# A change to a kernel

A Trainium2 kernel in raw Bass. Each change is traced through the code before it is run; then its result is given, and at the end why.

## The inputs

From the reference program:

~~~python
D_MODEL = 1024
BATCH = 1
SEQ = 256
DEPTH = 2
N_MIXERS = 2
POOL_WINDOWS = (2, 4, 8, 16)
N_POOL_GROUPS = len(POOL_WINDOWS)
POOL_GROUP_DIM = D_MODEL // N_POOL_GROUPS
HEAD_DIM = 64
N_HEADS = D_MODEL // HEAD_DIM
DIL_CONFIGS = ((128, 1), (512, 4), (2048, 16))
N_DIL_GROUPS = len(DIL_CONFIGS)
ATTN_WIDTH = N_HEADS * HEAD_DIM
QKV_WIDTH = N_DIL_GROUPS * 3 * ATTN_WIDTH
D_FF = 2816
MACARON_WEIGHT = 0.5
ALPHA = (2.0 * DEPTH) ** 0.25
BETA = (8.0 * DEPTH) ** -0.25
LN_EPS = 1e-5
MASK_VALUE = -1e30
CTX_LEN = 256
GRID_W = 64
EPS = 1e-6
N_MOD = 9
FNET_GROUPS = 4
FNET_GROUP_DIM = 128
FNET_DIM = FNET_GROUPS * FNET_GROUP_DIM
NA_HEADS = 8
NA_HEAD_DIM = 64
NA_DIM = NA_HEADS * NA_HEAD_DIM
NA_KH = 8
NA_KW = 16
AB_IN_DIM = FNET_DIM + 3 * NA_DIM
AB_OUT_DIM = FNET_DIM + NA_DIM
MLA_HEADS = 8
MLA_NOPE = 128
MLA_ROPE = 64
MLA_V = 128
MLA_Q_RANK = 384
MLA_KV_RANK = 128
MLA_IN_DIM = MLA_Q_RANK + MLA_KV_RANK + MLA_ROPE
ROPE_BASE = 10000.0
Q_BLOCK = 128
def setup_inputs(seed=0):
    out = dict(first_inputs(seed))
    for name, value in second_inputs(seed + 1).items():
        if name != "x":
            out[name + "_2"] = value
    return out
def setup_inputs(seed=0):
    import zlib
    import numpy as np
    out = dict(_drawn_inputs(seed))
    spreads = {}
    factors = {'norm_g_2': 8.0,
     'ab_rpb_2': 8.0,
     'mla_g_q_2': 8.0,
     'mla_g_kv_2': 24.094,
     'final_g_2': 7.884}
    for name, (base, spread) in spreads.items():
        noise = np.random.default_rng([zlib.crc32(name.encode()), seed]).standard_normal(out[name].shape)
        drawn = base * np.exp(spread * noise) if base else spread * noise
        out[name] = jnp.asarray(drawn.astype(out[name].dtype))
    for name, factor in factors.items():
        out[name] = (out[name] * factor).astype(out[name].dtype)
    return out
~~~

## The kernel

This version passes the check below. Parts that the changes do not touch are left out, as marked.

~~~python
from contextlib import ExitStack
import numpy as np
import concourse.bass as bass
from concourse import mybir
F32 = mybir.dt.float32
F32R = mybir.dt.float32r
ALU = mybir.AluOpType
ACT = mybir.ActivationFunctionType
AX_X = mybir.AxisListType.X
P = 128
S = 256
D = 1024
DC = D // P
F = 2816
FC = F // P
DEPTH = 2
# ... lines 17 to 22 left out
NA_HEADS = 8
# ... lines 24 to 29 left out
GRID_W = 64
GRID_H = S // GRID_W
RPB_H, RPB_W = 15, 31
UNIT = 2048
RAW_SLOTS = 4
SPLIT_SLOTS = 3
H_CHUNKS = 24
FAR = 1e32
class Engine:
    def __init__(self, sem):
        self.sem, self.count, self.queue, self.seen = sem, 0, [], {}
    def wait(self, *marks):
        for mark in marks:
            if isinstance(mark, list):
                self.wait(*mark)
            elif mark is not None and self.seen.get(mark[0].name, 0) < mark[1]:
                self.seen[mark[0].name] = mark[1]
                self.queue.append(lambda e, m=mark: e.wait_ge(m[0], m[1]))
    def run(self, op, *marks):
        self.wait(*marks)
        self.count += 1
        self.queue.append(lambda e: op(e).then_inc(self.sem, 1))
        return (self.sem, self.count)
    def quiet(self, op, *marks):
        self.wait(*marks)
        self.queue.append(op)
    def dma(self, out, in_, slot, *marks):
        self.wait(*marks)
        slot[1] += 16
        self.queue.append(lambda e: e.dma_start(out, in_).then_inc(slot[0], 16))
        return (slot[0], slot[1])
# ... lines 61 to 63 left out
def build_program(nc, a, out):
    with ExitStack() as ctx:
        place = [nc.sbuf_base + (-nc.sbuf_base) % 64]
        def at(name, shape, dtype, offset):
# ... lines 68 to 77 left out
        m["in_hi"] = sb("in_hi", [P, DC, 2 * S], F32R)
        m["in_lo"] = sb("in_lo", [P, DC, 2 * S], F32R)
# ... lines 80 to 84 left out
        m["hi"] = [sb(f"hi{i}", [P, UNIT], F32R) for i in range(SPLIT_SLOTS)]
        m["lo"] = [sb(f"lo{i}", [P, UNIT], F32R) for i in range(SPLIT_SLOTS)]
# ... lines 87 to 89 left out
        m["const"] = sb("const", [P, 2048])
        m["ident"] = sb("ident", [P, P])
        m["mean_w"] = sb("mean_w", [P, P])
        m["stat"] = sb("stat", [P, 4, 2 * S])
        m["cols"] = sb("cols", [P, 512])
# ... lines 95 to 98 left out
        m["rpb"] = sb("rpb", [NA_HEADS * RPB_H, P])
        m["ada_acc"] = sb("ada_acc", [P, 2, 512])
        m["ones"] = sb("ones", [P, 1])
        m["banks"] = [ctx.enter_context(nc.psum_tensor(f"bank{i}", [P, 512], F32)) for i in range(8)]
# ... lines 103 to 108 left out
        plan = []
        Program(nc, a, out, m, sems, plan, True).emit()
        program = Program(nc, a, out, m, sems, plan, False)
# ... lines 112 to 118 left out
class Program:
    def __init__(self, nc, a, out, m, sems, plan, dry):
        self.nc, self.a, self.out, self.m, self.plan, self.dry = nc, a, out, m, plan, dry
        self.pe, self.act, self.dve, self.pool, self.sync = (
            Engine(sems[n]) for n in ("pe", "act", "dve", "pool", "sync"))
        self.slot = {n: [sems[n], 0] for n in sems}
        self.loaded = self.at = self.split = self.taken = 0
        self.raw_landed, self.raw_read, self.hi_done, self.lo_done, self.used = {}, {}, {}, {}, {}
        self.next_bank, self.bank_free = 0, [None] * 8
        self.ada_halves = [(layer, n, half) for layer in range(DEPTH) for n in range(N_MOD * D // 512)
                           for half in range(2)]
        self.ada_period, self.ada_ticks = 3, 0
        self.ada_done, self.ada_summed, self.mod_ready = {}, None, [None] * DEPTH
        self.x_ready = [None] * (2 * DC)
        self.in_ready = []
        self.norm, self.norm_chunk_read = None, {}
        self.norm_added, self.norm_sum = {}, {}
        self.norming = None
        self.in_read = None
        self.h_read = None
        self.tmp_read = []
        self.stat_read = []
    def load_unit(self, i):
        parts = self.plan[i][0]
        for first, src in parts:
            n = src.shape[1] * src.shape[2]
# ... lines 145 to 150 stand in the diff
        before = self.used[j - SPLIT_SLOTS] if j >= SPLIT_SLOTS else None
        self.hi_done[j] = self.act.run(
            lambda e: e.activation(hi[:, 0:n], raw[:, 0:n], ACT.Copy), self.raw_landed[i], before)
        self.lo_done[j] = self.dve.run(
            lambda e: e.tensor_tensor(lo[:, 0:n], raw[:, 0:n], hi[:, 0:n].bitcast(F32), ALU.subtract),
            self.raw_landed[i], self.hi_done[j], before)
# ... lines 157 to 165 stand in the diff
                self.split_unit(self.at, self.split)
                self.split += 1
            self.at += 1
    def weights(self, src, parts=None, ahead=SPLIT_SLOTS):
        A, B = src.shape[1], src.shape[2]
        assert A * B <= UNIT and src.shape[0] == P
        j = self.taken
        self.taken += 1
        if self.dry:
            self.plan.append((parts or [(0, src)], A, B, None))
        else:
            self.split_until(j + ahead)
            self.pe.wait(self.hi_done[j], self.lo_done[j])
        s = j % SPLIT_SLOTS
        hi, lo = (self.m[k][s][:, 0:A * B].rearrange("p (a b) -> p a b", a=A) for k in ("hi", "lo"))
        return j, hi, lo
    def bank(self):
# ... lines 183 to 185 left out
        self.pe.wait(self.bank_free[b])
        self.bank_free[b] = "held"
# ... lines 188 to 191 left out
    def mm3(self, out, w, x, start, stop, mark=False):
# ... lines 193 to 195 left out
    def transpose(self, out, in_, mark=False):
        n = in_.shape[0]
        op = lambda e: e.transpose(out, in_, self.m["ident"][0:n, 0:n])
        return self.pe.run(op) if mark else self.pe.quiet(op)
    def project(self, w_dram, n_out, x, N, evacuate, backwards=False):
        K = w_dram.shape[0] // P
        view = w_dram.rearrange("(k p) n -> p k n", p=P)
        width = min(2 * P, n_out)
        for c0 in sorted(range(0, n_out, width), reverse=backwards):
            if self.norming and N == 2 * S:
                unit, hi, lo = self.weights(view[:, :, c0:c0 + width], ahead=SPLIT_SLOTS - 1)
                taken = self.start_product(unit, hi, lo)
            else:
                unit, hi, lo = self.weights(view[:, :, c0:c0 + width])
                taken = self.product(unit, hi, lo, width, K, x, N, self.advance if self.norming else None)
            for i, (b, ps, mark) in enumerate(taken):
                evacuate(c0 // P + i, b, ps, mark)
        return mark
    def project_gated(self, w_dram, layer, slot):
        x, x0, x1 = (self.stage_in(t0, n) for t0, n in ((0, 2 * S), (0, S), (S, S)))
        view = w_dram.rearrange("(k p) n -> p k n", p=P)
        residual = self.add_gated(layer, slot, (0, 1))
# ... lines 218 to 220 left out
        unit, hi, lo = self.weights(view[:, :, D - 2 * P:])
        for s in (0, 1):
            residual = self.add_gated(layer, slot, (s,))
# ... lines 224 to 233 left out
    def accumulate(self, hi, lo, taken, K, x, t0, n, midway=None):
# ... lines 235 to 245 left out
    def product(self, unit, hi, lo, width, K, x, N, midway=None):
        taken = self.open_banks(width)
        marks = self.accumulate(hi, lo, taken, K, x, 0, N, midway)
        self.used[unit] = marks[-1]
        return [(t[2], t[3], mark) for t, mark in zip(taken, marks)]
    def start_product(self, unit, hi, lo):
        taken = self.open_banks(2 * P)
        self.accumulate(hi, lo, taken, DC, self.stage_in(0, S), 0, S, self.advance)
        marks = self.accumulate(hi, lo, taken, DC, self.stage_in(S, S), S, S)
# ... lines 255 to 258 left out
        self.advance()
    def advance(self):
        if next(self.norming, "over") == "over":
            self.norming = None
    def stage_in(self, lo_t, n):
        hi, lo = self.m["in_hi"], self.m["in_lo"]
        streams = range(lo_t // S, (lo_t + n) // S)
        def chunk(k):
            ready = self.in_ready[k]
            self.pe.wait([ready[s] for s in streams] if isinstance(ready, dict) else ready)
# ... lines 269 to 319 stand in the diff
        for d in range(DC):
# ... lines 321 to 336 stand in the diff
            return
        layer, n, half = self.ada_halves.pop(0)
        if self.dry:
            view = self.a["ada_w_2"][layer].rearrange("(k p) n -> p k n", p=P)
            src = view[:, 4 * half:4 * half + 4, 512 * n:512 * n + 512]
            self.plan.append(([(0, src)], 4, 512, (layer, n, half)))
        if half:
            self.ada_sum(layer, n)
    def ada_products(self, i, layer, n, half):
        m, acc = self.m, self.m["ada_acc"]
        raw = m["raw"][i % RAW_SLOTS][:, :].rearrange("p (k n) -> p k n", k=4)
        added = {c: self.ada_done.get((layer, n, 0)) for c in range(2)}
        for k in range(4):
            for c in range(2):
                o, w, factor = acc[:, c, :], raw[:, k, :], m["c_silu"][:, 4 * half + k, c:c + 1]
                if half == k == 0:
                    op = lambda e, o=o, w=w, f=factor: e.tensor_scalar(o, w, f, None, ALU.mult)
                else:
                    op = lambda e, o=o, w=w, f=factor: e.scalar_tensor_tensor(o, w, f, o, ALU.mult, ALU.add)
                mark = added[c] = self.dve.run(op, self.raw_landed[i], self.c_ready, self.ada_summed,
                                               added.get(c))
        self.raw_read[i] = self.ada_done[layer, n, half] = mark
    def ada_sum(self, layer, n):
        m, acc = self.m, self.m["ada_acc"]
        self.pe.wait(self.ada_done.get((layer, n, 1)), self.mean_ready)
        b, ps = self.bank()
        for j in range(4):
            for c in range(2):
                mark = self.mm(ps[:, 2 * j + c:2 * j + c + 1], acc[:, c, j * P:(j + 1) * P],
                               m["ones"][:, 0:1], mark=j == 3 and c == 1)
        self.ada_summed = mark
        bias = self.col[f"ada_b_2.{layer}"] + 4 * n
        bias = m["cols"][:, bias:bias + 4][:, :, None].broadcast_to([P, 4, 2])
        done = self.dve.run(lambda e: e.tensor_tensor(
# ... lines 371 to 377 stand in the diff
        gate, up = (w.rearrange("(k p) n -> p k n", p=P) for w in (w_gate, w_up))
        down = w_down.rearrange("(f p) n -> p f n", p=P)
        h_hi, h_lo = (m[k][:, :].rearrange("p (f t) -> p f t", t=N) for k in ("h_hi", "h_lo"))
        room = H_CHUNKS * S // N
        groups = [(0, FC)] if FC <= room else [(0, room), (room, FC)]
        gates = m["stat"]
        split_h = []
        for first, last in groups:
            h_ready = {}
            for f0 in range(first, last, 2):
                products = start(gate[:, :, 0:2 * P], up[:, :, 0:2 * P]) if start and f0 == 0 else []
                for w in (gate, up)[len(products):]:
                    if self.norming:
                        unit, hi, lo = self.weights(w[:, :, 0:2 * P], ahead=SPLIT_SLOTS - 1)
                        products.append(self.start_product(unit, hi, lo))
                        continue
                    unit, hi, lo = self.weights(w[:, :, f0 * P:f0 * P + 2 * P])
# ... lines 395 to 398 left out
                for f in (f0, f0 + 1):
# ... lines 400 to 402 left out
                    dh, dl = h_hi[:, f - first, :], h_lo[:, f - first, :]
                    slot_read = split_h[-2:-1] if len(split_h) > 1 else self.stat_read
                    silu = act.run(lambda e, s=s, g=g: e.activation(s, g[:, 0:N], ACT.Silu), g_mark,
                                   slot_read)
                    self.bank_free[bg] = silu
                    prod = dve.run(lambda e, s=s, u=u, o=h32: e.scalar_tensor_tensor(
                        o, s, 0.5, u[:, 0:N], ALU.mult, ALU.mult), silu, u_mark, slot_read)
                    self.bank_free[bu] = prod
                    hi_w = act.run(lambda e, o=dh, i=h32: e.activation(o, i, ACT.Copy), prod, self.h_read)
                    lo_w = dve.run(lambda e, o=dl, i=h32, h=dh: e.tensor_tensor(
                        o, i, h.bitcast(F32), ALU.subtract), hi_w, self.h_read)
                    split_h.append(lo_w)
                    h_ready[f] = [hi_w, lo_w]
                if extra and f0 == 4:
                    extra()
# ... lines 418 to 431 stand in the diff
                            mark = self.mm3(taken[d][1][:, 0:N],
                                            (hi[:, f - f0, d * P:d * P + P], lo[:, f - f0, d * P:d * P + P]),
                                            (h_hi[:, f - first, :], h_lo[:, f - first, :]),
                                            f == first, f == last - 1, mark=f == f1 - 1)
                        if f1 == last:
# ... lines 437 to 443 stand in the diff
                         for i, (f0, f1) in enumerate(parts)]
                for s in (0, 1):
                    taken = [self.bank(), self.bank()]
                    for (f0, f1), (unit, hi, lo) in zip(parts, units):
                        for d in range(2):
                            for f in range(f0, f1):
                                mark = self.mm3(
                                    taken[d][1][:, 0:S],
                                    (hi[:, f - f0, d * P:d * P + P], lo[:, f - f0, d * P:d * P + P]),
                                    [h[:, f - first, s * S:s * S + S] for h in (h_hi, h_lo)],
                                    f == first, f == last - 1, mark=f == f1 - 1)
                            if f1 == last:
                                b, ps = taken[d]
                                self.bank_free[b] = residual(by_stream + d, ps, mark, True, (s,))
                        if s == 1:
                            self.used[unit] = mark
                            if f0 == parts[0][0]:
# ... lines 461 to 463 left out
    def add_scaled(self, t0):
        def residual(d, ps, mark, last=True):
            x = self.m["x"][:, d, t0:t0 + S]
            done = self.dve.run(lambda e: e.scalar_tensor_tensor(
                x, x, ALPHA, ps[:, 0:S], ALU.mult, ALU.add), mark, self.x_ready[d])
            self.x_ready[d] = done
            self.feed_norm(d)
            return done
        return residual
    def add_gated(self, layer, slot, streams):
        def residual(d, ps, mark, last=True, part=streams):
            for s in part:
                x = self.m["x"][:, d, s * S:s * S + S]
                gate = self.m["mod"][:, layer, slot * DC + d, s:s + 1]
                p = ps[:, (s - part[0]) * S:(s - part[0] + 1) * S]
                done = self.dve.run(lambda e, x=x, g=gate, p=p: e.scalar_tensor_tensor(
# ... lines 480 to 487 left out
    def feed_norm(self, d, streams=(0,)):
        m, act, dve = self.m, self.act, self.dve
        kind, all_streams, _ = self.norm
        t0, N = streams[0] * S, S * len(streams)
# ... lines 492 to 502 left out
        elif d:
            total = tmp[:, 0, S:2 * S]
            first = x[:, 0, :] if d == 1 else total
# ... lines 506 to 513 left out
    def mean_of(self, stream, total):
        b, ps = self.bank()
        self.pe.wait(self.norm_added[stream], self.mean_ready)
        mark = self.mm(ps[:, 0:S], self.m["mean_w"][:, :], total, mark=True)
        self.norm_sum[stream] = (b, ps, mark)
        self.norm_chunk_read = {}
    def inv_root(self, b, ps, N, mark, factor, eps, silu_next=False, t0=0, meanwhile=None):
# ... lines 521 to 524 left out
        self.bank_free[b] = var
# ... lines 526 to 534 left out
    def layer_norm(self, index, permuted=False, split=True, meanwhile=None):
# ... lines 536 to 539 left out
        b, ps, mark = self.norm_sum[0]
        b2, ps2 = self.bank()
        step = 2
        for r0 in range(0, DC, step):
            r = slice(r0, r0 + step)
            mean = ps[:, 0:S][:, None, :].broadcast_to([P, step, S])
# ... lines 546 to 548 left out
            pe.wait(sq)
# ... lines 550 to 552 left out
        self.bank_free[b] = sub
# ... lines 554 to 558 left out
        low_parts = []
        for d in range(DC):
# ... lines 561 to 570 left out
            high = None
            if split:
                high = act.run(lambda e, hi=hi, c=c_, g=gain, b=bias: e.activation(
# ... lines 574 to 589 left out
        self.stat_read = [normed]
        self.tmp_read = [full, high, normed]
# ... lines 592 to 603 left out
    def rms_chunks(self, layer, shift, s, chunks, ready, *marks):
        m, act, dve = self.m, self.act, self.dve
        tmp = m["tmp"][:, :].rearrange("p (d t) -> p d t", d=DC)
        tok = slice(s * S, s * S + S)
        y = m["stat"][:, 1, tok]
        high = {}
# ... lines 610 to 614 left out
        for d in chunks:
            x, o, hi = (v[:, d, tok] for v in (m["x"], tmp, m["in_hi"]))
            g, sh = m["gain"][:, d, s:s + 1], m["mod"][:, layer, shift * DC + d, s:s + 1]
            scaled = dve.run(lambda e, o=o, x=x, g=g: e.scalar_tensor_tensor(
# ... lines 619 to 625 left out
    def rms_both(self, layer, i, shift, scale):
# ... lines 627 to 631 left out
        b, ps, mark0 = self.norm_sum[0]
# ... lines 633 to 635 left out
        self.in_ready = ready
# ... lines 637 to 639 left out
        b, ps, mark1 = self.norm_sum[1]
# ... lines 641 to 643 left out
        done = self.rms_chunks(layer, shift, 1, range(DC), ready, root1, mark1)
        self.stat_read = self.tmp_read = [done]
    def rms_mod(self, layer, i, shift, scale, s=0, silu_next=True):
        gained = self.rms_gain(layer, i, scale)
        b, ps, mark = self.norm_sum[s]
        y, root = self.inv_root(b, ps, S, mark, 1.0, RMS_EPS, silu_next=silu_next, t0=s * S)
        if not isinstance(self.in_ready[0], dict):
            self.in_ready = [{} for _ in range(DC)]
        done = self.rms_chunks(layer, shift, s, range(DC), self.in_ready, root, mark, gained)
        self.stat_read = self.tmp_read = [done]
    def pool_mixer(self):
        m, act, dve, pe, a = self.m, self.act, self.dve, self.pe, self.a
        PAD, W = 8, S + 16
        padded = m["tmp"][:, 0:DC * W].rearrange("p (d t) -> p d t", d=DC)
        sums = m["tmp"][:, DC * W:DC * W + 4 * W].rearrange("p (i d t) -> p i d t", i=2, d=2)
# ... lines 659 to 679 stand in the diff
                step = dve.run(lambda e, d=dst, s=src, n=n, h=half: e.tensor_tensor(
                    d, s[:, :, 0:n], s[:, :, h:h + n], ALU.add), step, u_ready[2 * g + 1])
                src, half = sums[:, i % 2], half * 2
# ... lines 683 to 698 stand in the diff
        for e_ in reversed(range(DC)):
            g, j = e_ // 2, (e_ % 2) * P
            pe.wait(mixed_ready[g])
            b, ps = self.bank()
            for c in range(2):
                k = 2 * g + c
                mark = self.mm3(ps[:, 0:S], (whi[:, k, j:j + P], wlo[:, k, j:j + P]),
                                (h_hi[:, k, :], h_lo[:, k, :]), c == 0, c == 1, mark=c == 1)
            t = m["stat"][:, 2 + e_ % 2, 0:S]
            scale = m["cols"][:, self.col["pool_scale"] + e_:][:, 0:1]
            hi, lo = h_hi[:, DC + e_, :], h_lo[:, DC + e_, :]
            scaled = act.run(lambda e, t=t, ps=ps, s=scale: e.activation(t, ps[:, 0:S], ACT.Copy, scale=s),
                             mark, prev[0], y_ready.get(e_ + 2), self.cols_ready)
            self.bank_free[b] = scaled
            high = act.run(lambda e, hi=hi, t=t: e.activation(hi, t, ACT.Copy), scaled)
            y_ready[e_] = dve.run(lambda e, lo=lo, t=t, hi=hi: e.tensor_tensor(
                lo, t, hi.bitcast(F32), ALU.subtract), high)
        self.used[unit] = mark
        self.stat_read = [y_ready[0]]
        residual = self.add_scaled(0)
        def add(d, b, ps, mark):
            self.bank_free[b] = residual(d, ps, mark)
        def y(k):
            pe.wait(y_ready[k])
            return h_hi[:, DC + k, :], h_lo[:, DC + k, :]
        self.h_read = self.project(a["pool_w_out"][0], D, y, S, add)
    def attend(self, items):
# ... lines 726 to 729 left out
        for step in range(n_items + 2):
            if step < n_items:
# ... lines 732 to 738 left out
                if it["bias"]:
                    ready = it["bias"](p, ps, [s["scores"], slot_free])
                    self.bank_free[b] = ready
                    src = p
                else:
                    ready, src = s["scores"], ps[:, 0:n]
# ... lines 745 to 751 left out
            if 1 <= step <= n_items:
# ... lines 753 to 757 left out
                pe.wait(s["exp"])
# ... lines 759 to 765 left out
            if step >= 2:
# ... lines 767 to 769 left out
                total, inv = (m["soft"][:, i, (step - 2) % 4:(step - 2) % 4 + 1] for i in (2, 3))
                b, ps = self.bank()
                pe.wait(s["back"], it.get("ready"))
# ... lines 773 to 777 left out
                done = dve.run(lambda e, o=it["o"], ps=ps, w=it["width"], inv=inv: e.tensor_scalar(
# ... lines 779 to 781 left out
    def turn_rows(self, rows, n_tiles, chunk0, n_chunks, ready):
        m, act, dve, pe = self.m, self.act, self.dve, self.pe
        N = n_tiles * P
        pe.wait(ready)
        marks = []
        for c in range(n_chunks):
# ... lines 788 to 792 left out
            high = act.run(lambda e, hi=hi, ps=ps: e.activation(hi, ps[:, 0:N], ACT.Copy), mark,
                           self.in_read)
            low = dve.run(lambda e, lo=lo, ps=ps, hi=hi: e.tensor_tensor(
# ... lines 796 to 798 left out
        self.tmp_read = [mark]
        return marks
    def value_rows(self, w_dram, x, n_tiles, dst):
# ... lines 802 to 805 left out
        done = []
        for c0 in range(0, n, width):
            unit, hi, lo = self.weights(view[:, :, c0:c0 + width])
            for t in range(n_tiles):
                b, ps = self.bank()
                for k in range(K):
                    xh, xl = x(k)
                    tok = slice(t * P, (t + 1) * P)
# ... lines 814 to 823 left out
    def dilated_mixer(self):
# ... lines 825 to 830 left out
        rows = m["tmp"][:, 0:2048].rearrange("p (t n) -> p t n", t=2)
# ... lines 832 to 834 left out
        for hq in range(HEADS // 4):
# ... lines 836 to 841 left out
            for g in range(DIL_GROUPS):
                for which, dst, factor in ((0, qT, HEAD ** -0.5), (1, kT, 1.0)):
                    def keep(c, b, ps, mark, g=g, dst=dst, factor=factor):
                        done = act.run(lambda e: e.activation(dst[:, g, c, :], ps[:, 0:S], ACT.Copy,
                                                              scale=factor), mark, self.h_read)
                        self.bank_free[b] = done
                        ready.append(done)
# ... lines 849 to 855 left out
            pe.wait(*ready)
            for h in range(4):
                for t in range(2):
# ... lines 859 to 873 left out
                    items.append(dict(
# ... lines 875 to 877 left out
                        o=rows[:, t, (hq * 4 + h) * HEAD:(hq * 4 + h + 1) * HEAD]))
            done, summed[hq % 2] = self.attend(items)
            self.tmp_read = [summed[hq % 2]]
        self.h_read = summed[(HEADS // 4 - 1) % 2]
        turned = self.turn_rows(lambda t: rows[:, t, :], 2, 0, DC, done)
        residual = self.add_scaled(0)
        tmp = m["stat"]
        def add(d, b, ps, mark):
            t = tmp[:, d % 2, 0:S]
            natural = ps[:, 0:S].rearrange("p (a b c) -> p c b a", a=4, b=4)
            copied = act.run(lambda e: e.activation(t.rearrange("p (c b a) -> p c b a", a=4, b=4), natural,
                                                    ACT.Copy), mark, self.x_ready[max(d - 2, 0)],
                             self.stat_read)
            self.bank_free[b] = copied
            residual(d, t, copied)
        self.in_ready = turned
        self.in_read = self.project(a["attn_w_out"][0], D, self.stage_in(0, S), S, add)
# ... lines 895 to 906 stand in the diff
    def na_bias_loads(self):
        bias = self.m["work"][:, 8192:8192 + 4096].rearrange("p (h t n) -> p h t n", h=NA_HEADS, t=2)
        self.na_bias, scratch, free = bias, self.a["scratch"], self.h_read
        self.sync.wait(self.rpb_stored)
        for h in range(NA_HEADS):
            for qr in range(GRID_H):
                row = h * RPB_H + RPB_H // 2 - qr
                src = bass.AP(scratch.tensor, row * GRID_W * P + GRID_W - 1,
                              [[P - 1, GRID_W], [GRID_W * P, GRID_H], [1, GRID_W]])
                p0 = (qr % 2) * GRID_W
                dst = bias[p0:p0 + GRID_W, h, qr // 2, :].rearrange("p (r c) -> p r c", r=GRID_H)
                self.na_bias_landed = self.sync.dma(dst, src, self.slot["bias"], free)
# ... lines 919 to 926 left out
    def fourier_na_mixer(self, layer):
        m, act, dve, pe, a = self.m, self.act, self.dve, self.pe, self.a
        w_in = a["ab_w_in_2"][0]
        N = 2 * S
# ... lines 931 to 935 left out
        def keeper(name, dst, factor=1.0):
            def keep(c, b, ps, mark):
                ready[name] = act.run(lambda e: e.activation(dst[:, c, :], ps[:, 0:N], ACT.Copy,
                                                             scale=factor), mark, self.h_read)
                self.bank_free[b] = ready[name]
# ... lines 941 to 945 left out
        pe.wait(ready["u"], self.const_tables)
# ... lines 947 to 957 left out
        v_done, self.in_read = self.value_rows(w_in[:, 1536:2048], x, 4, lambda t: v[:, t, :])
        next(bias_loads)
        turned = []
        pe.wait(spec_ready)
        for g in range(4):
# ... lines 963 to 968 left out
            high = act.run(lambda e, hi=hi, ps=ps: e.activation(hi, ps[:, 0:N], ACT.Copy), mark, self.in_read)
            low = dve.run(lambda e, lo=lo, ps=ps, hi=hi: e.tensor_tensor(
# ... lines 971 to 973 left out
        self.tmp_read = [mark]
        self.mask_na_bias()
        rows = m["tmp"][:, 0:2048].rearrange("p (t n) -> p t n", t=4)
        pe.wait(ready["q"], ready["k"], v_done)
# ... lines 978 to 993 left out
        done, summed = self.attend(items)
        self.h_read = summed
        turned += self.turn_rows(lambda t: rows[:, t, :], 4, 4, 4, done)
        self.in_ready = turned
        self.project_gated(a["ab_w_out_2"][0], layer, 5)
    def mla_mixer(self, layer):
        m, act, dve, pe, a = self.m, self.act, self.dve, self.pe, self.a
        N = 2 * S
# ... lines 1002 to 1005 left out
        tmp, work = m["tmp"], m["work"]
# ... lines 1007 to 1034 left out
        self.in_read = self.project(w_in[:, 512:576], 64, xk, N, keep_kr)
        pe.wait(ready["kr"], tables)
        b1, both = self.bank()
# ... lines 1038 to 1040 left out
        r0 = dve.run(lambda e: e.tensor_tensor(spare[:, 0:S], other[:, 0:S], sin, ALU.mult), m2, h_free, tables)
        self.bank_free[b2] = r0
        r1 = dve.run(lambda e: e.tensor_copy(kr[:, S:N], both[:, S:N]), m1, m2)
        r2 = dve.run(lambda e: e.tensor_tensor(kr[:, 0:S], both[:, 0:S], cos, ALU.mult))
        self.bank_free[b1] = r2
        kr_done = dve.run(lambda e: e.tensor_tensor(kr[:, 0:S], kr[:, 0:S], spare[:, 0:S], ALU.add), r0, r2)
        sq = m["tmp"][:, 1536:2560]
        def latent_norm(chunks, n, width, gain, his, los, marks):
            b, ps = self.bank()
            for d, c in enumerate(chunks):
                q = work[:, 7680 + d * n:7680 + (d + 1) * n]
                s = act.run(lambda e, q=q, c=c: e.activation(q, c, ACT.Square), marks[d], h_free)
                pe.wait(s)
# ... lines 1054 to 1065 left out
        kv_ready, mark = latent_norm([ckv], N, P, self.col["mla_g_kv_2"], [ckv_hi], [ckv_lo], [ready["kv"]])
        h_free = [h_free, mark]
        q_ready, mark = latent_norm([cq[:, c, :] for c in range(3)], S, Q_RANK, self.col["mla_g_q_2"],
                                    [cq_hi[:, c, :] for c in range(3)], [cq_lo[:, c, :] for c in range(3)],
                                    [ready[c] for c in range(3)])
        self.h_read = [h_free, mark]
        w_uq = a["mla_w_uq_2"][0].rearrange("(k p) n -> p k n", p=P)
        pe.wait(q_ready)
        for j in range(MLA_HEADS // 2):
            cols = w_uq[:, :, j * 384:(j + 1) * 384]
# ... lines 1076 to 1078 left out
            for part in range(3):
# ... lines 1080 to 1088 left out
                else:
# ... lines 1090 to 1092 left out
                    pe.wait(c1)
# ... lines 1094 to 1101 left out
        unit, hi, lo = self.weights(a["mla_w_uk_2"][0].rearrange("(k p) n -> p k n", p=P))
        pe.wait(kv_ready)
# ... lines 1104 to 1110 left out
        v_done, mark = self.value_rows(a["mla_w_uv_2"][0], lambda k: (ckv_hi, ckv_lo), 4,
                                       lambda t: v[:, t, :])
        self.tmp_read = [mark, kv_ready, q_ready]
        rows = m["tmp"][:, 0:2048].rearrange("p (t n) -> p t n", t=2)
        pe.wait(q_done, kn_done, v_done, kr_done)
# ... lines 1116 to 1127 left out
        done, summed = self.attend(items)
        self.h_read = summed
        turned = self.turn_rows(lambda t: rows[:, t, :], 2, 0, DC, done)
        residual = self.add_gated(layer, 5, (0,))
        def add(d, b, ps, mark):
            self.bank_free[b] = residual(d, ps, mark)
        self.in_ready = turned
        self.in_read = self.project(a["mla_w_o_2"][0], D, self.stage_in(0, S), S, add)
    def finish(self):
        m, dve, act, pe = self.m, self.dve, self.act, self.pe
        b, ps, mark = self.norm_sum[0]
        y, root = self.inv_root(b, ps, S, mark, 1.0, RMS_EPS)
        g0 = self.col["final_g_2"]
        rows = m["work"][:, 0:2048].rearrange("p (t n) -> p t n", t=2)
        out = self.out.rearrange("b (t p) d -> p (b t) d", p=P)
        for d in range(DC):
            x, g = m["x"][:, d, 0:S], m["cols"][:, g0 + d:g0 + d + 1]
            n = dve.run(lambda e, x=x, g=g: e.scalar_tensor_tensor(x, x, g, y, ALU.mult, ALU.mult), root)
            pe.wait(n)
# ... lines 1147 to 1149 left out
            o = rows[:, :, d * P:(d + 1) * P]
            done = act.run(lambda e, o=o, ps=ps: e.activation(
                o, ps[:, 0:S].rearrange("p (t n) -> p t n", t=2), ACT.Copy), mark, self.h_read)
            self.bank_free[b] = done
        self.sync.wait(self.sync.dma(out, rows, self.slot["out"], done))
    def emit(self):
        a = self.a
        self.setup()
        both = (0, 1)
        for i in range(DEPTH):
            w = [a[f"ffn1_w_{k}"][i] for k in ("gate", "up", "down")]
            extra = None
            if i == 0:
# ... lines 1163 to 1179 stand in the diff
        for layer in range(DEPTH):
            last = layer == DEPTH - 1
            w = [a[f"ffn_w_{k}_2"][layer, 0] for k in ("gate", "up", "down")]
            self.norm_of("rms", both, self.rms_both(layer, 1, 3, 4))
            self.ffn(*w, 2 * S, self.add_gated(layer, 2, both),
                     start=self.first_products if layer == 0 else None)
            if last:
                self.norm_of("rms")
                self.mla_mixer(layer)
                self.rms_mod(layer, 2, 6, 7)
                self.norm_of("rms")
            else:
                self.norm_of("rms", both, self.rms_both(layer, 2, 6, 7))
                self.fourier_na_mixer(layer)
                self.const_read = [self.h_read, self.dve_mark()]
# ... lines 1195 to 1199 left out
    def first_context_norm(self):
# ... lines 1201 to 1206 left out
    def first_products(self, gate, up):
        norm = self.norm
        latents, context = self.stage_in(0, S), self.stage_in(S, S)
        units, banks, products = [], [], []
# ... lines 1211 to 1220 left out
        for (unit, hi, lo), taken in zip(units, banks):
# ... lines 1222 to 1229 left out
def tables():
# ... lines 1231 to 1234 left out
        lo, hi = np.clip(t - w // 2, 0, S), np.clip(t + w // 2, 0, S)
# ... lines 1236 to 1240 left out
    d0 = np.where(dist <= 64, dist, FAR)
# ... lines 1242 to 1245 left out
        tiles.append(np.concatenate([d0[r], d1[r, r], d2[r, r]], axis=1))
# ... lines 1247 to 1252 left out
    col = t % GRID_W
# ... lines 1254 to 1257 left out
    inv = (10000.0 ** (-np.arange(0, 32, 2, dtype=f32) / f32(32))).astype(f32)
# ... lines 1259 to 1282 left out
def build(nc, shapes):
# ... lines 1284 to 1286 left out
    a["scratch"] = nc.dram_tensor("rpb_rows", (NA_HEADS * RPB_H, GRID_W, P), F32, kind="Internal").ap()
# ... lines 1288 to 1304 left out
~~~

## The check

Each version is built for the chip and then run in the instruction-level simulator with its race detector on. The run must end, and the outputs must be finite and agree with the reference within bounds. A version can fail by a data race, a semaphore race, a deadlock, NaN or inf, wrong values, a read of memory that it has not written, or a refusal by the build. The simulator fills memory that was never written with NaN and refuses most reads of bytes that still belong to an earlier tile. The race detector takes semaphore waits and drains, with what follows from them, as order. Queue order serves between TensorE's matmuls and transposes, except in the row-tile case below; on another engine it does not order a compute instruction's write after an earlier compute instruction's read, whatever the distance. It also counts as data races, when nothing orders them, two engines on one PSUM bank and 32-partition quadrant, reads included; two matmuls from different row tiles of one tiling mode into one bank and quadrant; and two Pool instructions in which different Q7 cores both read or both write the same 16 partitions, the cores being counted from each operand's start partition. A wait on an engine's compute instruction covers its earlier compute instructions. Most reads of SBUF or PSUM bytes last written under another tensor's name are refused, padding included.

## Change 1, to the kernel above

~~~diff
--- before.py
+++ after.py
@@ -145,6 +145,10 @@
             dst = self.m["raw"][i % RAW_SLOTS][:, first:first + n].rearrange("p (a b) -> p a b", b=src.shape[2])
             self.raw_landed[i] = self.sync.dma(dst, src, self.slot[f"raw{i % RAW_SLOTS}"],
                                                self.raw_read.get(i - RAW_SLOTS))
+    def load_until(self, end):
+        while self.loaded < min(end, len(self.plan)):
+            self.load_unit(self.loaded)
+            self.loaded += 1
     def split_unit(self, i, j):
         n, s = self.plan[i][1] * self.plan[i][2], j % SPLIT_SLOTS
         raw, hi, lo = self.m["raw"][i % RAW_SLOTS], self.m["hi"][s], self.m["lo"][s]
@@ -157,9 +161,7 @@
         self.raw_read[i] = [self.hi_done[j], self.lo_done[j]]
     def split_until(self, end):
         while not self.dry and self.split < end and self.at < len(self.plan):
-            while self.loaded < min(self.at + RAW_SLOTS, len(self.plan)):
-                self.load_unit(self.loaded)
-                self.loaded += 1
+            self.load_until(self.at + RAW_SLOTS)
             if self.plan[self.at][3]:
                 self.ada_products(self.at, *self.plan[self.at][3])
             else:
@@ -269,51 +271,51 @@
             return hi[:, k, lo_t:lo_t + n], lo[:, k, lo_t:lo_t + n]
         return chunk
     def setup(self):
-        m, a, act, dve, pe, sync, pool = self.m, self.a, self.act, self.dve, self.pe, self.sync, self.pool
+        m, a, dve, pe, sync = self.m, self.a, self.dve, self.pe, self.sync
         tok = m["tmp"][:, :].rearrange("p (s t d) -> p s t d", s=2, t=2)
+        x_in = sync.dma(tok[:, 0, :, :], a["x"].rearrange("b (t p) d -> p (b t) d", p=P), self.slot["tokens"])
         consts = sync.dma(m["ident"][:, :], a["k_ident"], self.slot["consts"])
-        x_in = sync.dma(tok[:, 0, :, :], a["x"].rearrange("b (t p) d -> p (b t) d", p=P), self.slot["tokens"])
-        mean = dve.run(lambda e: e.memset(m["mean_w"][:, :], 1.0 / D))
-        mean = dve.run(lambda e: e.memset(m["ones"][:, :], 1.0))
-        rows = m["work"]
-        plan = [
+        self.load_until(RAW_SLOTS)
+        self.row_plan = [
             [(0, "ln_gain", 48), (48, "ln_bias", 48)],
             [(0, "norm_g_2", 48), (48, "pool_scale", 8), (56, "final_g_2", 8), (64, "mla_g_q_2", 3),
              (67, "mla_g_kv_2", 1), (68, "c_2", 8), (76, "c_ctx_2", 8)],
             [(0, "ada_b_2.0", 72)],
             [(0, "ada_b_2.1", 72)],
         ]
-        n_rows, landed = [], None
-        for g, parts in enumerate(plan):
+        self.col = {}
+        for g, parts in enumerate(self.row_plan):
             for r0, name, n in parts:
-                src = a[name]
-                landed = act.dma(rows[r0:r0 + n, g * P:(g + 1) * P], src, self.slot["rows"])
-            n_rows.append(r0 + n)
-        self.context_landed = act.dma(tok[:, 1, :, :], a["ctx_2"].rearrange("b (t p) d -> p (b t) d", p=P),
-                                      self.slot["context"])
-        self.const_tables = act.dma(m["const"][:, :], a["k_block1"], self.slot["table"])
+                self.rows_landed = sync.dma(m["stat"][r0:r0 + n, 3, g * P:(g + 1) * P], a[name],
+                                            self.slot["rows"])
+                self.col[name] = g * P + r0
+        self.context_landed = sync.dma(tok[:, 1, :, :], a["ctx_2"].rearrange("b (t p) d -> p (b t) d", p=P),
+                                       self.slot["context"])
+        self.const_tables = sync.dma(m["const"][:, :], a["k_block1"], self.slot["table"])
+        dve.run(lambda e: e.memset(m["ones"][:, :], 1.0))
+        self.mean_ready = dve.run(lambda e: e.memset(m["mean_w"][:, :], 1.0 / D))
+        self.rpb_zero = dve.run(lambda e: e.memset(m["rpb"][:, :], 0.0))
         pe.wait(consts)
         self.transpose_in(tok[:, 0], x_in, 0)
-        pe.wait(landed)
-        self.col = {}
+    def columns(self):
+        m, act, pe = self.m, self.act, self.pe
+        pe.wait(self.rows_landed)
         b, ps = self.bank()
-        for g, n in enumerate(n_rows):
-            mark = self.transpose(ps[:, g * P:g * P + n], rows[0:n, g * P:(g + 1) * P], mark=g == 3)
-            for r0, name, k in plan[g]:
-                self.col[name] = g * P + r0
-        read = act.run(lambda e: e.activation(m["cols"][:, 0:96], ps[:, 0:96], ACT.Copy), mark)
-        read = act.run(lambda e: e.activation(m["cols"][:, 128:212], ps[:, 128:212], ACT.Copy))
-        for g in (2, 3):
-            read = act.run(lambda e, g=g: e.activation(
-                m["cols"][:, g * P:g * P + 72], ps[:, g * P:g * P + 72], ACT.Copy))
-        self.bank_free[b] = read
-        self.cols_ready = read
+        sizes = [parts[-1][0] + parts[-1][2] for parts in self.row_plan]
+        for g, n in enumerate(sizes):
+            mark = self.transpose(ps[:, g * P:g * P + n], m["stat"][0:n, 3, g * P:(g + 1) * P], mark=g == 3)
+        for g, n in enumerate(sizes):
+            read = act.run(lambda e, g=g, n=n: e.activation(
+                m["cols"][:, g * P:g * P + n], ps[:, g * P:g * P + n], ACT.Copy), mark)
+        self.bank_free[b] = self.cols_ready = read
+        self.stat_read = [mark]
         c0 = self.col["c_2"]
         c_view = m["cols"][:, c0:c0 + 16].rearrange("p (v d) -> p d v", v=2)
         self.c_ready = act.run(lambda e: e.activation(m["c_silu"][:, :, :], c_view, ACT.Silu), read)
-        self.load_rpb()
-        self.mean_ready = mean
-        self.h_read = mark
+    def first_gate(self, gate, up):
+        products = [self.product(*self.weights(gate), 2 * P, DC, self.stage_in(0, S), S)]
+        self.columns()
+        return products
     def transpose_in(self, tok, landed, stream):
         m, t0 = self.m, stream * S
         self.pe.wait(landed)
@@ -321,16 +323,17 @@
             b, ps = self.bank()
             for t in range(2):
                 mark = self.transpose(ps[:, t * P:(t + 1) * P], tok[:, t, d * P:(d + 1) * P], mark=t == 1)
-            x = m["x"][:, d, t0:t0 + S]
+            x, hi, lo = (m[k][:, d, t0:t0 + S] for k in ("x", "in_hi", "in_lo"))
+            high = None
+            if stream == 0:
+                high = self.act.run(lambda e, hi=hi, ps=ps: e.activation(hi, ps[:, 0:S], ACT.Copy), mark)
             done = self.dve.run(lambda e, x=x, ps=ps: e.tensor_copy(x, ps[:, 0:S]), mark)
-            self.bank_free[b] = self.x_ready[stream * DC + d] = done
+            self.bank_free[b] = [high, done]
+            self.x_ready[stream * DC + d] = done
             if stream == 0:
-                self.in_ready.append(self.split_act(d, t0, x, done))
+                self.in_ready.append(self.dve.run(lambda e, lo=lo, x=x, hi=hi: e.tensor_tensor(
+                    lo, x, hi.bitcast(F32), ALU.subtract), high, done))
         self.tmp_read = self.tmp_read + [mark]
-    def split_act(self, d, t0, x, mark, n=S):
-        hi, lo = (self.m[k][:, d, t0:t0 + n] for k in ("in_hi", "in_lo"))
-        h = self.act.run(lambda e: e.activation(hi, x, ACT.Copy), mark, self.in_read)
-        return self.dve.run(lambda e: e.tensor_tensor(lo, x, hi.bitcast(F32), ALU.subtract), h)
     def ada_tick(self):
         self.ada_ticks += 1
         if not self.ada_halves or self.ada_ticks % self.ada_period:
@@ -371,7 +374,7 @@
             m["mod"][:, layer, 4 * n:4 * n + 4, :], ps[:, 0:8].rearrange("p (j c) -> p j c", c=2), bias,
             ALU.add), mark, self.cols_ready)
         self.bank_free[b] = self.mod_ready[layer] = done
-    def ffn(self, w_gate, w_up, w_down, N, residual, extra=None, before_down=None,
+    def ffn(self, w_gate, w_up, w_down, N, residual, extra=None, in_down=None,
             start=None):
         m, act, dve, pe = self.m, self.act, self.dve, self.pe
         x = self.stage_in(0, N)
@@ -418,14 +421,14 @@
             self.stat_read = split_h[-1:]
             if last == FC:
                 act.quiet(lambda e: e.preload_act_table_set("natural_log_exp_and_others"))
-            if before_down:
-                before_down()
             parts = [(f, min(f + 8, last)) for f in range(first, last, 8)]
             by_stream = DC - 2 if N == 2 * S and last == FC else DC
             for d0 in range(0, by_stream, 2):
                 taken = [self.bank(), self.bank()]
                 for f0, f1 in parts:
                     unit, hi, lo = self.weights(down[:, f0:f1, d0 * P:d0 * P + 2 * P])
+                    if in_down and d0 == 0 and f0 == first:
+                        in_down()
                     for d in range(2):
                         for f in range(f0, f1):
                             pe.wait(*h_ready[f])
@@ -437,7 +440,8 @@
                             b, ps = taken[d]
                             self.bank_free[b] = residual(d0 + d, ps, mark, last == FC)
                     self.used[unit] = mark
-                    self.ada_tick()
+                    if d0 < DC - 2:
+                        self.ada_tick()
             if by_stream < DC:
                 parts = [(first, last - 7), (last - 7, last)]
                 units = [self.weights(down[:, f0:f1, by_stream * P:], ahead=SPLIT_SLOTS - i)
@@ -659,21 +663,13 @@
         mean = m["work"][:, 0:0 + 2 * S]
         zero = dve.run(lambda e: e.memset(padded[:, :, 0:PAD], 0.0), self.tmp_read)
         zero = dve.run(lambda e: e.memset(padded[:, :, PAD + S:], 0.0))
-        u_ready = {}
-        def keep(d, b, ps, mark):
-            u_ready[d] = act.run(lambda e: e.activation(padded[:, d, PAD:PAD + S], ps[:, 0:S], ACT.Copy),
-                                 mark, self.tmp_read)
-            self.bank_free[b] = u_ready[d]
-        self.in_read = self.project(a["pool_w_in"][0], D, self.stage_in(0, S), S, keep, True)
+        u_ready, mixed_ready = {}, {}
         h_hi, h_lo = (m[k][:, :].rearrange("p (f t) -> p f t", t=S) for k in ("h_hi", "h_lo"))
         inverse = m["const"][:, 0:4 * S].rearrange("p (g t) -> p g t", g=4)
-        mixed_ready = {}
         prev = [self.stat_read, self.stat_read]
-        for g in reversed(range(4)):
+        def window(g):
             stat = m["stat"][:, g % 2, :].rearrange("p (d t) -> p d t", d=2)
-            src, half = padded[:, 2 * g:2 * g + 2, :], 1
-            n = W
-            step = zero
+            src, half, n, step = padded[:, 2 * g:2 * g + 2, :], 1, W, zero
             for i in range(g + 1):
                 n -= half
                 dst = sums[:, i % 2, :, 0:n]
@@ -683,16 +679,25 @@
             first = PAD - half // 2
             inv = inverse[:, g, :][:, None, :].broadcast_to([P, 2, S])
             u = padded[:, 2 * g:2 * g + 2, PAD:PAD + S]
-            step = dve.run(lambda e, s=src, f=first, inv=inv, o=stat: e.tensor_tensor(
-                o, s[:, :, f:f + S], inv, ALU.mult), step, self.const_tables, prev[g % 2])
-            step = dve.run(lambda e, u=u, o=stat: e.tensor_tensor(o, o, u, ALU.subtract), step)
+            step = dve.run(lambda e: e.tensor_tensor(stat, src[:, :, first:first + S], inv, ALU.mult),
+                           step, self.const_tables, prev[g % 2])
+            step = dve.run(lambda e: e.tensor_tensor(stat, stat, u, ALU.subtract), step)
             hi, lo = h_hi[:, 2 * g:2 * g + 2, :], h_lo[:, 2 * g:2 * g + 2, :]
-            high = act.run(lambda e, hi=hi, i=stat: e.activation(hi, i, ACT.Copy), step, self.h_read)
-            low = dve.run(lambda e, lo=lo, hi=hi, i=stat: e.tensor_tensor(
-                lo, i, hi.bitcast(F32), ALU.subtract), high, self.h_read)
+            high = act.run(lambda e: e.activation(hi, stat, ACT.Copy), step, self.h_read)
+            low = dve.run(lambda e: e.tensor_tensor(lo, stat, hi.bitcast(F32), ALU.subtract), high,
+                          self.h_read)
             prev[g % 2] = [high, low]
             mixed_ready[g] = low
-        self.tmp_read = [step]
+            return step
+        def keep(d, b, ps, mark):
+            u_ready[d] = act.run(lambda e: e.activation(padded[:, d, PAD:PAD + S], ps[:, 0:S], ACT.Copy),
+                                 mark, self.tmp_read)
+            self.bank_free[b] = u_ready[d]
+            if d % 2:
+                windowed.append(window(d // 2))
+        windowed = []
+        self.in_read = self.project(a["pool_w_in"][0], D, self.stage_in(0, S), S, keep, True)
+        self.tmp_read = windowed[-1:]
         view = a["pool_w_group"][0].rearrange("g (c p) e -> p (g c) e", p=P)
         unit, whi, wlo = self.weights(view)
         y_ready = {}
@@ -895,12 +900,11 @@
         self.stat_read = [self.x_ready[DC - 1]]
     def load_rpb(self):
         pad = self.m["rpb"]
-        zero = self.dve.run(lambda e: e.memset(pad[:, :], 0.0))
         src = self.a["ab_rpb_2"][0].rearrange("h r c -> (h r) c")
         first = GRID_W - 1 - (RPB_W // 2)
-        got = self.act.dma(pad[:, first:first + RPB_W], src, self.slot["rpb"], zero)
+        got = self.sync.dma(pad[:, first:first + RPB_W], src, self.slot["rpb"], self.rpb_zero)
         copies = pad[:, None, :].broadcast_to([NA_HEADS * RPB_H, GRID_W, P])
-        self.rpb_stored = self.act.dma(self.a["scratch"], copies, self.slot["rpb"], got)
+        self.rpb_stored = self.sync.dma(self.a["scratch"], copies, self.slot["rpb"], got)
     def load_mixer_tables(self):
         self.const_tables = self.sync.dma(self.m["const"][:, 0:1792], self.a["k_mixer"],
                                           self.slot["table"], self.const_read)
@@ -1163,17 +1167,18 @@
                 tok = self.m["tmp"][:, 2048:4096].rearrange("p (t d) -> p t d", t=2)
                 extra = lambda: self.transpose_in(tok, self.context_landed, 1)
             self.norm_of("ln")
-            self.ffn(*w, S, self.add_scaled(0), extra=extra)
+            self.ffn(*w, S, self.add_scaled(0), extra=extra, start=self.first_gate if i == 0 else None)
             self.layer_norm(i * 3, permuted=i == 1)
             if i == 0:
                 self.pool_mixer()
             else:
+                self.load_rpb()
                 self.dilated_mixer()
                 self.const_read = self.dve_mark()
             self.layer_norm(i * 3 + 1)
             w = [a[f"ffn2_w_{k}"][i] for k in ("gate", "up", "down")]
             self.ffn(*w, S, self.add_scaled(0),
-                     before_down=self.first_context_norm if i == DEPTH - 1 else None)
+                     in_down=self.first_context_norm if i == DEPTH - 1 else None)
             if i < DEPTH - 1:
                 self.layer_norm(i * 3 + 2)
         self.ada_period = 2
~~~

### Trace

1. The hunks in order.
- a. New `load_until`: raw slots, `raw{i}` semaphores.
- b. `split_until` calls it.
- c. `setup`: all DMAs move to sync; rows land in `stat[:, 3]` instead of `work`; four units preloaded; memsets reordered; `rpb_zero` added. New `columns` and `first_gate`. `self.h_read = mark` removed.
- d. `transpose_in`: `high` reads `ps` on ACT; `bank_free[b] = [high, done]`; `split_act` removed.
- e. `before_down` renamed `in_down`.
- f. `in_down()` is called after the first down `weights`, with two banks held.
- g. `ada_tick` skipped for `d0 = 6`.
- h. `pool_mixer`: the loop over g becomes `window(g)`, called from `keep`.
- i. `load_rpb` on sync, waits `rpb_zero`.
- j. `emit`: `start=self.first_gate`, `load_rpb()` at i = 1, `in_down`.

2. Hunks a, b, and the early call. Does `load_until(RAW_SLOTS)` misbehave in the dry pass? `plan` is empty there, so `min(4, 0) = 0` and nothing loads. In the real pass units 0 to 3 go to slots 0 to 3, `raw_read.get(-4..-1)` is None, and each `raw{i}` reaches 16. The later `load_until(0 + 4)` finds `loaded = 4` and skips. Equivalent.

3. Hunk c, semaphores. The rows number 2 + 7 + 1 + 1 = 11 DMAs on `rows`. `rows_landed` is the last mark, 176, so `pe.wait(self.rows_landed)` needs every one. `tokens`, `consts`, `context` each carry one DMA here. The DVE memsets take counts 1 (`ones`), 2 (`mean_w`), 3 (`rpb`); `mean_ready` = 2 covers `ones`. No ambiguous wait arises.

4. Hunk c, shapes. `stat[:, 3]` is 512 wide, four groups of 128. `sizes` = 96, 76 + 8 = 84, 72, 72. The old copy `128:212` is 84 wide, which agrees. The transposes read `stat[0:n, 3, ...]`, exactly the rows written. The four `cols` copies all run on ACT after `mark`, so that bank has one reader.

5. Hunk d, stream 0, called from `setup`. Take d = 0 with bank b. PE issues two transposes into `ps[:, 0:128]` and `ps[:, 128:256]`; the second returns `mark` = (pe, 1). Then:
- `high = self.act.run(... e.activation(hi, ps[:, 0:S], ACT.Copy), mark)`: ACT waits pe ≥ 1, reads `ps[:, 0:256]` on 128 partitions, and takes ACT count 1.
- `done = self.dve.run(... e.tensor_copy(x, ps[:, 0:S]), mark)`: DVE waits pe ≥ 1, reads the same 256 columns on all four quadrants, and takes DVE count 4.

Is there an order between the two readers? `done` lists only `mark`. The DVE instructions ahead of it are the three memsets, which wait on nothing, so DVE has seen no ACT value. ACT has issued nothing before `high`, since its DMAs moved to sync, and waits on no DVE value. Both are released by one increment.

6. Could the surrounding lines supply it? The `lo` subtraction waits `high, done`, but stands after `done` on DVE, so it orders only what follows. `bank_free[b] = [high, done]` holds back PE's next use of the bank, not one reader against the other. For d = 3, DVE has seen ACT ≥ 3 through the subtraction of d = 2; `high` of d = 3 is count 4, not covered, and ACT still waits only pe ≥ 4. For d = 7, DVE has seen 7 and `high` is 8. All eight trips leave the pair unordered. In the old code `split_act` read the SBUF copy `x` after `done`, leaving DVE the only reader of the bank. The Trainium skill, "PSUM — Partial Sum Buffer", states that two different engines on one bank and quadrant collide, a ScalarE read with a VectorE read included. The check counts the same as a data race. This is a fault at d = 0 of `setup`.

7. Hunk d, the rest. The dropped `self.in_read` wait was None during `setup`. For stream 1 `high` is None, `wait` skips None inside the list, and DVE alone reads the bank. `in_ready[d]` is the subtraction, which follows `high`, so PE's wait covers both halves.

8. `first_gate` and `columns`. `first_gate` receives `gate[:, :, 0:256]`, returns one product, and `(gate, up)[1:]` then takes `up`. Two banks are held when `columns` takes a third. `columns` sets `stat_read = [mark]`; for the first two chunks `slot_read` is `stat_read`, so `silu` and `prod` wait for the row transposes, and later chunks follow through ACT and `split_h`. Could `c_ready` be needed earlier? `weights` in `first_gate` splits up to unit 3; ada units seem to enter the plan only at a third tick in the down loop, well after. The removed `h_read = mark` guarded `work`, which no longer holds the rows. These close.

9. Hunks f, g. `in_down` runs once: FC = 22, room = 24·256/256 = 24, one group, `d0 == 0 and f0 == first`. The body of `first_context_norm` is left out. Ticks: `ada_halves` holds 2·18·2 = 72. An N = 256 ffn has 3 parts, so ticks drop from 4·3 = 12 to 9, as d0 = 6 fails `d0 < 6`. With N = 512 room is 12; the first group loses the two ticks of d0 = 6, the second stops at d0 = 4 anyway. Whether each `mod` block is still ready in time rests on left-out lines.

10. Hunk h. `project(..., True)` visits c0 = 768, 512, 256, 0, and evacuates d = 6, 7, 4, 5, 2, 3, 0, 1. `window` fires at d = 7, 5, 3, 1, so g = 3, 2, 1, 0, the old order. `u_ready[2 * g + 1]` is set just before, and covers `u_ready[2g]` on ACT. The lambdas without defaults close over locals of one call; `src` and `step` change only inside the loop, before those lambdas. Is `sums` overwritten under a reader? The first add of `window(2)` waits `zero` and `u_ready[5]`. That ACT copy follows `high` of `window(3)`, which waited the subtraction, itself after the multiply reading `sums`. ACT's wait precedes the copy, so the chain holds. `windowed[-1:]` is the step of g = 0, as before.

11. Hunks i, j. `got` waits DVE ≥ 3 and brings `rpb` to 16; sync waits 16 before issuing the second DMA, which brings 32. `na_bias_loads` waits `rpb_stored`, assigned at i = 1, before the second block. Sync stalls only on a memset and its own DMA, so no cycle forms.

12. Weighing. One fault is established on printed lines: `high` on ACT and `done` on DVE read the same PSUM bank, each waiting only on `mark`. It holds on every schedule and is met on the first bank the kernel uses. The open points of step 9 lie much later. No new operand looks illegal: ACT reads fp32 PSUM and writes the float32r `in_hi` in SBUF. The forecast is a data race by PSUM bank conflict in `transpose_in`.

Verdict before the run: it fails with a data race (chance of passing: 3 in 100).

### Result

The version failed with a data race.

~~~text
PsumBankConflict: PSUM bank conflict (core 0): Activation READ(bank0) and the earlier DVE READ(bank0) both use PSUM bank 0, partitions 0-31, and nothing orders them: the earlier instruction is DVE instruction #4 and engine Activation is only synchronized with DVE instructions through #0.
Prior Instruction I-4275 : DVE TensorCopy wait:S[pe_done]>=1 out=[dt.float32@x_49_set:[[4096, 128], [1, 256]]] in=[dt.float32@bank0_set:[[512, 128], [1, 256]]]  update:S[dve_done]++1
Current Instruction I-1379 : ACT Activation wait:S[pe_done]>=1 out=[dt.float32r@in_hi_50_set:[[4096, 128], [1, 256]]] in=[dt.float32@bank0_set:[[512, 128], [1, 256]], 0, 1, 0] func=ActivationFunctionType.Copy  update:S[act_done]++1
~~~

## Trying a fix

Steps 5 and 6 found this fault. ACT `high` and DVE `done`, which is DVE instruction #4 after three memsets, both read bank 0 on `pe_done` >= 1; ACT is synchronized with DVE only through #0. Adding `high` to the waits of `done` supplies the missing order.

~~~diff
--- before.py
+++ after.py
@@ -328,5 +328,5 @@
             if stream == 0:
                 high = self.act.run(lambda e, hi=hi, ps=ps: e.activation(hi, ps[:, 0:S], ACT.Copy), mark)
-            done = self.dve.run(lambda e, x=x, ps=ps: e.tensor_copy(x, ps[:, 0:S]), mark)
+            done = self.dve.run(lambda e, x=x, ps=ps: e.tensor_copy(x, ps[:, 0:S]), mark, high)
             self.bank_free[b] = [high, done]
             self.x_ready[stream * DC + d] = done
~~~

With `high` as a wait of `done`, the DVE read follows the ACT read in every bank of stream 0. In stream 1 `high` is None and is skipped. `high` waits only for PE, so no cycle forms, and `lo` already needed both marks. No count changes. The remaining risk is a second fault that the first one hid, in the moved `in_down`, whose body is left out, or in the dropped `ada_tick` calls. A pass is more likely than not. Chance of passing: 80 in 100.

The patched version passed the check.

The run confirms the cause: with `high` among the waits of `done`, the check passes and no second fault shows; the patched version was not run on a chip. The patch cures the fault and keeps the ACT read of PSUM. It gives up the overlap of the two reads and leaves `high` redundant in `bank_free[b]`. Making `high` wait for `done` would order them too. No run tested hunks f and g alone.

## Why change 1 failed

The deciding rule is that two engines may not use one PSUM bank and quadrant unordered, reads included. It comes from the check and from the Trainium skill, "PSUM — Partial Sum Buffer". Before the change DVE was the bank's only reader, because `split_act` read the SBUF copy `x`.

The results on a chip could be wrong too (not run): that page says that the colliding readers mostly get wrong data.

The trace in hindsight. Steps 5 and 6 decided it and hold. One statement in step 10 is false: `step` does not change only inside the loop, as the multiply and the subtraction after it assign it again. This does no harm, because no lambda reads `step`.

Step 8 rested on left-out lines for the place of `h32` and on a false claim that ada units enter "only at a third tick in the down loop": `ada_tick` is also called in the gate and up loop, where the third tick comes at f0 = 2, but `columns` has set `c_ready` by then. Step 9 left `first_context_norm` and `mod` readiness open, both on left-out lines. The patched version changes one line of `transpose_in` and passes, which settles these doubts for the simulator check, not for the chip. The trace named no second fault.

To carry over. When a change points an engine's read at a PSUM tile in place of its SBUF copy, list every engine that reads or writes that bank and, where two of them share a 32-partition quadrant, check that waits order one after the other, directly or through other instructions. A shared wait on the producer's mark does not order two readers.
